# Small transformer: four attention layers, two MLPs and a final norm

A Trainium2 kernel in raw Bass, and a series of changes to it. Each change is traced through the code, then its result is given.

The kernel runs one 256-token sequence through four attention layers and two MLPs, with the activations kept on chip in `x`, `z` and `mix`. Weights stream through two slots and are split into a high and a low part, so that three matmul products stand for one full-precision product. Attention runs over numbered pairs of heads: the Pool engine stages q and k, PE transposes and multiplies, the Vector engine adds biases and takes row maxima, the Scalar engine exponentiates, and buffers and banks alternate with the parity of the pair. The sparse and latent layers run most of their pairs in hardware loops with register-valued semaphore targets. Each engine has its own instruction stream, and only counting semaphores such as `scores_done`, `probs_turned`, `roped` and `u_lo_done` order the engines and their pipelines.

## The inputs

The reference program's inputs, by name, type and shape:

~~~text
x: float32 [1, 256, 1024]
even_ln_g: float32 [1, 1024]
even_w_in: float32 [1, 1024, 4104]
even_w_out: float32 [1, 1024, 1024]
a_q_norm_g: float32 [1, 64]
a_k_norm_g: float32 [1, 64]
a_lambda_q1: float32 [1, 64]
a_lambda_k1: float32 [1, 64]
a_lambda_q2: float32 [1, 64]
a_lambda_k2: float32 [1, 64]
a_subln_g: float32 [1, 128]
b_q_norm_g: float32 [1, 64]
b_k_norm_g: float32 [1, 64]
b_forget_bias: float32 [1, 8]
odd_ln_g: float32 [1, 1024]
odd_w_in: float32 [1, 1024, 3328]
odd_w_out: float32 [1, 1024, 1024]
c_q_norm_g: float32 [1, 64]
c_k_norm_g: float32 [1, 64]
c_sinks: float32 [1, 8]
d_q_norm_g: float32 [1, 64]
d_k_norm_g: float32 [1, 64]
d_rel_bias: float32 [1, 8, 320]
positions_2: int32 [1, 256]
attn_norm_2: float32 [2, 1024]
mlp_norm_2: float32 [2, 1024]
a_w_in_2: float32 [1, 1024, 2120]
a_w_out_2: float32 [1, 1024, 1024]
b_w_in_2: float32 [1, 1024, 672]
b_q_norm_2: float32 [1, 384]
b_kv_norm_2: float32 [1, 256]
b_w_q_up_2: float32 [1, 384, 1536]
b_w_kv_up_2: float32 [1, 256, 2048]
b_w_out_2: float32 [1, 1024, 1024]
mlp_w_up_2: float32 [2, 1024, 4096]
mlp_w_down_2: float32 [2, 4096, 1024]
final_norm_2: float32 [1024]
~~~

## The kernel

This version passes the check below. Parts that the changes do not touch are left out, as marked.

~~~python
import math
from contextlib import ExitStack
import numpy as np
import concourse.bass as bass
from concourse import mybir
from concourse.alu_op_type import AluOpType as ALU
F32 = mybir.dt.float32
F32R = mybir.dt.float32r
I32 = mybir.dt.int32
ACT = mybir.ActivationFunctionType
AX = mybir.AxisListType
P = 128
SEQ = 256
T = SEQ // P
DM = 1024
KC = DM // P
HD = 64
EPS = 1e-6
MASKED = -1e30
HIDDEN = -3e38
TAKEN = -3.3e38
N_EVEN, N_ODD, N_DSA, N_MLA = 4104, 3328, 2120, 672
Q_LORA, KV_LORA, ROPE = 384, 256, 32
Q_UP, KV_UP = 1536, 2048
FF_BLOCKS = 8
TOPK = 64
BLOCK = 512
LAM_INIT = 0.8 - 0.6 * math.exp(0.0)
G_EVEN, G_ODD, G_DSA, G_MLA, G_MLP0, G_MLP1, G_QL, G_KVL, G_SUB, G_HEAD = 0, 8, 16, 24, 32, 40, 48, 51, 53, 54
GAIN_ROWS = G_HEAD + 8
R_LAM, R_FB, R_SINK, R_FREQ = 0, 256, 264, 272
ROW_PARAMS = R_FREQ + 24
def weight_units():
    units, first = [], {}
    def columns(stage, matrix, kind, start, end, width, kc=KC, split=1, row=0):
        first.setdefault(stage, len(units))
        for c in range(start, end, width):
            w = min(width, end - c)
            units.append((matrix, kind, row, kc, c, w, [(i * (w // split), w // split) for i in range(split)]))
# ... lines 40 to 48 left out
    def mlp(m):
        first[f"mlp{m}"] = len(units)
        for b in range(FF_BLOCKS + 1):
            if b < FF_BLOCKS:
                units.append((f"up{m}", "up", 0, KC, b * BLOCK, BLOCK, [(0, 256), (256, 256)]))
            if b:
                units.append((f"down{m}", "down", 4 * (b - 1), 4, 0, DM, [(0, DM)]))
# ... lines 56 to 63 left out
def program(nc, w, x_in, gain_rows, row_params, positions, rel_band, final_gain, out, upto=99):
# ... lines 65 to 83 left out
    def w_view(u):
        matrix, _, row, kc, c, n, _ = units[u]
        return w[matrix][row * P:(row + kc) * P, c:c + n].rearrange("(k p) n -> p k n", p=P)
    ctx = ExitStack()
    with ctx:
        def sb(name, shape, dt=F32):
            return ctx.enter_context(nc.sbuf_tensor(name, shape, dt))
        def sem(name):
            return ctx.enter_context(nc.semaphore(name))
        x = sb("x", [P, T, DM])
        raw = [sb(f"raw{i}", [P, 4096]) for i in range(2)]
        w_hi = [sb(f"w_hi{i}", [P, 4096], F32R) for i in range(2)]
        w_lo = [sb(f"w_lo{i}", [P, 4096], F32R) for i in range(2)]
        h_hi = sb("h_hi", [P, KC, SEQ], F32R)
        h_lo = sb("h_lo", [P, KC, SEQ], F32R)
        mix = sb("mix", [P, T, DM])
        ident = sb("ident", [P, P])
        chunked = sb("chunked", [P, SEQ])
        gcols = sb("gcols", [P, GAIN_ROWS])
        g_mix = sb("g_mix", [P, KC])
        g_qk = sb("g_qk", [P, 4])
        rowp = sb("rowp", [P, ROW_PARAMS])
        lam4 = sb("lam4", [P, 4])
        wait_carrier = sb("wait_carrier", [P, 1])
        lam_diff = sb("lam_diff", [P, 1])
        lam_dot = sb("lam_dot", [P, 2])
        eps = sb("eps", [P, 1])
        pos_i = sb("pos_i", [P, T], I32)
        pos = sb("pos", [P, T])
        angle = sb("angle", [P, T, 24])
        turns = sb("turns", [P, T, 24])
        cosine = sb("cosine", [P, T, 24])
        sine = sb("sine", [P, T, 24])
        R_WIDTH = [2, 64, 8, 2, 52, 2, 2, 2, 4, 2, 2]
        ms = [sb(f"ms{i}", [P, n]) for i, n in enumerate(R_WIDTH)]
        rstd = [sb(f"rstd{i}", [P, n]) for i, n in enumerate(R_WIDTH)]
        r_tmp = sb("r_tmp", [P, 64])
        r_log = sb("r_log", [P, 64])
        rstd_sq = [sb(f"rstd_sq{i}", [P, T]) for i in range(2)]
        both = ExitStack()
        with both:
            def sa(name, shape, dt=F32):
                return both.enter_context(nc.sbuf_tensor(name, shape, dt))
            z = sa("z", [P, T * N_EVEN])
            tab = sa("tab", [P, 4096])
# ... lines 129 to 145 left out
        with mlpb:
            def sm(name, shape, dt=F32):
                return mlpb.enter_context(nc.sbuf_tensor(name, shape, dt))
# ... lines 149 to 153 left out
        bank = [ctx.enter_context(nc.psum_tensor(f"bank{i}", [P, BLOCK], F32)) for i in range(8)]
# ... lines 155 to 171 left out
        act_order, dve_order, pool_order = sem("act_order"), sem("dve_order"), sem("pool_order")
        relu_done, sq_done, u_hi_done, u_lo_done = sem("relu_done"), sem("sq_done"), sem("u_hi_done"), sem("u_lo_done")
        staged, qk_turned, qk_ready = sem("staged"), sem("qk_turned"), sem("qk_ready")
        scores_done, max_done, probs_done = sem("scores_done"), sem("max_done"), sem("probs_done")
        diff_done, probs_turned, pt_act, pt_dve = sem("diff_done"), sem("probs_turned"), sem("pt_act"), sem("pt_dve")
        attended, heads_out = sem("attended"), sem("heads_out")
        raw_max_done, inv_done = sem("raw_max_done"), sem("inv_done")
        forget_in, forget_log, forget_ready = sem("forget_in"), sem("forget_log"), sem("forget_ready")
        cum_done, cum_ready, bias_ready = sem("cum_done"), sem("cum_ready"), sem("bias_ready")
        gate_exp = sem("gate_exp")
        roped, ki_staged, index_turned, index_ready = sem("roped"), sem("ki_staged"), sem("index_turned"), sem("index_ready")
        logits_done, logits_relu, logits_added = sem("logits_done"), sem("logits_relu"), sem("logits_added")
        mla_roped, kr_staged = sem("mla_roped"), sem("kr_staged")
        final_done = sem("final_done")
        TURNS = {"even": (8, gcols, G_EVEN), "even_mix": (8, g_mix, 0), "odd": (8, gcols, G_ODD), "odd_mix": (8, None, 0),
                 "dsa": (8, gcols, G_DSA), "dsa_mix": (8, None, 0), "mlp0": (8, gcols, G_MLP0), "mla": (8, gcols, G_MLA),
                 "latent": (5, gcols, G_QL), "mla_mix": (8, None, 0), "mlp1": (8, gcols, G_MLP1)}
        turn_base, n = {}, 0
# ... lines 190 to 192 left out
        X_READY = {"odd": (evac_dve, dve_after[first["even_out"] + 1]), "dsa": (evac_dve, dve_after[first["odd_out"] + 1]),
                   "mlp0": (evac_dve, dve_after[first["dsa_out"] + 1]), "mla": (x_ready, 1),
                   "mlp1": (evac_dve, dve_after[first["mla_out"] + 1]), "final": (x_ready, 2)}
        PAIRS = {"A": 0, "B": 4, "C": 8, "D": 12, "S": 16, "L": 24}
# ... lines 197 to 213 left out
        def wait_from(e, s, value):
            if not isinstance(value, int) or value > 0:
                e.wait_ge(s, value)
# ... lines 217 to 245 left out
        def split_lo(e, u, i=None, per=0):
            if u >= len(units):
                return
            slot, size = u % 2, units[u][3] * units[u][5]
            e.wait_ge(hi_split, u + 1 if i is None else i * per + (u + 1))
            e.tensor_tensor(w_lo[slot][:, 0:size], raw[slot][:, 0:size], w_hi[slot][:, 0:size].bitcast(F32),
                            ALU.subtract).then_inc(lo_split, 1)
        def turn_pe(e, name, src):
            chunks = TURNS[name][0]
            for c in range(chunks):
                for t in range(T):
                    last = e.transpose(bank[4 + c // 2][:, (c % 2) * SEQ + t * P:(c % 2) * SEQ + (t + 1) * P],
                                       src[:, t, c * P:(c + 1) * P], ident[:, :])
                if c % 2 or c == chunks - 1:
                    last.then_inc(turned, 1)
# ... lines 261 to 279 left out
        def wait_turned(e, name):
            e.wait_ge(lo_turned, turn_base[name] + (TURNS[name][0] + 1) // 2)
        def unit_pe(e, u, i=None, per=0, chunk0=0):
# ... lines 283 to 285 left out
            lo = w_lo[slot][:, 0:kc * n].rearrange("p (k n) -> p k n", k=kc)
            e.wait_ge(lo_split, u + 1 if i is None else i * per + (u + 1))
            for b, (c0, cn) in enumerate(parts):
                j = pair_of[u] + b
# ... lines 290 to 307 left out
        def mm_value(u, b, i, per):
            v = mm_after[u] - len(units[u][6]) + b + 1
            return v if i is None else i * (mm_after[u + per] - mm_after[u]) + v
        def unit_z_act(e, u, dst, scale, i=None, per=0):
            for b, (c0, cn) in enumerate(units[u][6]):
                j = pair_of[u] + b
                e.wait_ge(mm_done, mm_value(u, b, i, per))
                c = units[u][4] + c0 if i is None else i * (per * units[u][5]) + (units[u][4] + c0)
                e.activation(dst[:, 0, bass.ds(c, cn)], bank[2 * (j % 2)][:, 0:cn], ACT.Copy, scale=scale).then_inc(evac_act, 1)
        def unit_z_dve(e, u, dst, scale, i=None, per=0):
            for b, (c0, cn) in enumerate(units[u][6]):
                j = pair_of[u] + b
                e.wait_ge(mm_done, mm_value(u, b, i, per))
                c = units[u][4] + c0 if i is None else i * (per * units[u][5]) + (units[u][4] + c0)
                e.tensor_scalar(dst[:, 1, bass.ds(c, cn)], bank[2 * (j % 2) + 1][:, 0:cn], scale, None, ALU.mult).then_inc(evac_dve, 1)
        def unit_x_dve(e, u):
            j, c = pair_of[u], units[u][4]
            e.wait_ge(mm_done, mm_after[u])
            e.tensor_tensor(x[:, 0, c:c + BLOCK], bank[2 * (j % 2)][:, :], x[:, 0, c:c + BLOCK], ALU.add)
            e.tensor_tensor(x[:, 1, c:c + BLOCK], bank[2 * (j % 2) + 1][:, :], x[:, 1, c:c + BLOCK], ALU.add).then_inc(evac_dve, 1)
        class Order:
            def __init__(self, e, s):
                self.e, self.s, self.n = e, s, 0
            def after(self, ins):
                ins.then_inc(self.s, 1)
                self.n += 1
                self.e.wait_ge(self.s, self.n)
        def x_squares_act(e, r):
            for t in range(T):
                ins = e.activation(mix[:, t, :], x[:, t, :], ACT.Square, scale=DM ** -0.5, accum_out=ms[r][:, t:t + 1])
            ins.then_inc(ms_ready[r], 1)
        def guess_act(e, order, r, count=1):
            n = R_WIDTH[r]
            e.wait_ge(ms_ready[r], count)
            order.after(e.activation(r_log[:, 0:n], ms[r][:, :], ACT.Ln, bias=eps[:, 0:1]))
            e.activation(rstd[r][:, :], r_log[:, 0:n], ACT.Exp, scale=-0.5).then_inc(guess_ready[r], 1)
        def newton_dve(e, order, r, square=None):
# ... lines 345 to 350 left out
            order.after(e.tensor_scalar(tmp, tmp, -0.5, 1.5, ALU.mult, ALU.add))
            if square is None:
                e.tensor_tensor(y, y, tmp, ALU.mult).then_inc(rstd_ready[r], 1)
            else:
                order.after(e.tensor_tensor(y, y, tmp, ALU.mult))
                e.tensor_tensor(square, y, y, ALU.mult).then_inc(rstd_ready[r], 1)
        def plus(g, n):
            return g + n
        def stage_wait_pool(e, g):
            wait_from(e, qk_turned, plus(g, -1))
        def turn_qk_pe(e, g, p):
            e.wait_ge(staged, plus(g, 1))
            wait_from(e, qk_ready, plus(g, -1))
            for j, src in enumerate((qs[p], ks[p])):
                for t in range(T):
                    last = e.transpose(bank[p][:, (2 * j + t) * P:(2 * j + t + 1) * P], src[:, t * P:(t + 1) * P], ident[:, :])
            last.then_inc(qk_turned, 1)
        def turn_qk_mla_pe(e, g, p):
            e.wait_ge(staged, plus(g, 1))
            e.wait_ge(qk_ready, plus(g, 0))
            for j, src in enumerate((qs_mla[p], ks_mla[p])):
                for m in range(4):
                    last = e.transpose(bank[j][0:96, m * P:(m + 1) * P], src[:, m * 96:(m + 1) * 96], ident[:, :])
            last.then_inc(qk_turned, 1)
        def qk_evac_act(e, g, p, scale):
            e.wait_ge(qk_turned, plus(g, 1))
            wait_from(e, scores_done, plus(g, -1))
            e.activation(qkT[p][:, 0:256], bank[p][:, 0:256], ACT.Copy, scale=scale)
            e.activation(qkT[p][:, 256:512], bank[p][:, 256:512], ACT.Copy).then_inc(qk_ready, 1)
        def qk_evac_mla_act(e, g, p):
            e.wait_ge(qk_turned, plus(g, 1))
            wait_from(e, scores_done, plus(g, -1))
            e.activation(qkT[p][0:96, 0:512], bank[0][0:96, :], ACT.Copy)
            e.activation(qkT[p][0:96, 512:1024], bank[1][0:96, :], ACT.Copy).then_inc(qk_ready, 1)
        def scores_pe(e, g, p, mla=False):
            e.wait_ge(qk_ready, plus(g, 1))
            for c in range(2):
                dst = bank[2 + 2 * p + c]
                if mla:
                    q, k = qkT[p][0:96, c * 256:(c + 1) * 256], qkT[p][0:96, 512 + c * 256:512 + (c + 1) * 256]
                else:
                    q, k = qkT[p][c * HD:(c + 1) * HD, 0:256], qkT[p][c * HD:(c + 1) * HD, 256:512]
                e.matmul(dst[:, 0:256], q[:, P:2 * P], k, start=True, stop=True)
                last = e.matmul(dst[:, 256:384], q[:, 0:P], k[:, 0:P], start=True, stop=True)
            last.then_inc(scores_done, 1)
        def row_max_dve(e, g, p, biases, scale=1.0, sink=None):
            e.wait_ge(scores_done, plus(g, 1))
            wait_from(e, probs_turned, plus(g, -1))
            if not isinstance(g, int):
                e.memset(wait_carrier[:, :], 0.0)
            for c in range(2):
                b1, b0 = biases[c]
                s = bank[2 + 2 * p + c]
                for t, cols, b in ((1, slice(0, 256), b1), (0, slice(256, 384), b0)):
                    last = e.tensor_tensor_reduce(sc[p][c][:, cols], s[:, cols], b, 1.0, MASKED, ALU.add, ALU.max,
                                                  row_max[p][:, 2 * c + t:2 * c + t + 1])
            last.then_inc(raw_max_done, 1)
            e.wait_ge(raw_max_done, plus(g, 1))
            if sink is not None:
                e.scalar_tensor_tensor(out=neg_max[p][:, :].rearrange("p (c t) -> p c t", c=2), in0=row_max[p][:, :].rearrange("p (c t) -> p c t", c=2), scalar=1.0, in1=sink, op0=ALU.mult, op1=ALU.max)\
                    .then_inc(sink_max, 1)
                e.wait_ge(sink_max, 2 * (g - PAIRS["C"]) + 1)
                e.tensor_scalar(neg_max[p][:, :], neg_max[p][:, :], -scale, None, ALU.mult).then_inc(sink_max, 1)
                e.wait_ge(sink_max, 2 * (g - PAIRS["C"]) + 2)
                e.tensor_tensor(sink_e[p][:, :].rearrange("p (c t) -> p c t", c=2), neg_max[p][:, :].rearrange("p (c t) -> p c t", c=2),
                                sink, ALU.add).then_inc(max_done, 1)
            else:
                e.tensor_scalar(neg_max[p][:, :], row_max[p][:, :], -scale, None, ALU.mult).then_inc(max_done, 1)
        def probs_act(e, g, p, scale=1.0, sink=False):
            e.wait_ge(max_done, plus(g, 1))
            wait_from(e, heads_out, plus(g, -1))
# ... lines 422 to 429 left out
        def turn_probs_pe(e, g, p, ready, value, comps=2):
            e.wait_ge(ready, value)
            for c in range(comps):
                for m in range(3):
                    last = e.transpose(bank[2 + 2 * p + c][:, m * P:(m + 1) * P], sc[p][c][:, m * P:(m + 1) * P], ident[:, :])
            last.then_inc(probs_turned, 1)
        def pt_evac_dve(e, g, p):
            e.wait_ge(probs_turned, plus(g, 1))
            wait_from(e, attended, plus(g, -1))
            e.tensor_copy(pT[p][:, 0, :], bank[2 + 2 * p][:, 0:384]).then_inc(pt_dve, 1)
        def pt_evac_act(e, g, p):
            e.wait_ge(probs_turned, plus(g, 1))
            wait_from(e, attended, plus(g, -1))
            e.activation(pT[p][:, 1, :], bank[3 + 2 * p][:, 0:384], ACT.Copy).then_inc(pt_act, 1)
        def attend_pe(e, g, p, value, width=HD, comps=2):
            e.wait_ge(pt_dve, plus(g, 1))
            if comps == 2:
                e.wait_ge(pt_act, plus(g, 1) - PAIRS["B"])
            wait_from(e, heads_out, plus(g, -1))
            for c in range(comps):
# ... lines 450 to 457 left out
        def heads_out_dve(e, g, p, dst, sink=False):
            e.wait_ge(probs_done, plus(g, 1))
            if sink:
                e.tensor_tensor(row_sum[p][:, :], row_sum[p][:, :], sink_e[p][:, :], ALU.add).then_inc(sink_sum, 1)
                e.wait_ge(sink_sum, g - PAIRS["C"] + 1)
            e.reciprocal(inv_sum[p][:, :], row_sum[p][:, :]).then_inc(inv_done, 1)
            e.wait_ge(inv_done, plus(g, 1) - PAIRS["B"])
            e.wait_ge(attended, plus(g, 1))
            e.tensor_tensor(dst, bank[6 + p][:, 0:256].rearrange("p (c t d) -> p c t d", c=2, t=T),
# ... lines 467 to 469 left out
        def staging(buf):
            return buf[:, 0:256].rearrange("p (t c d) -> p t c d", t=T, c=2)
        def heads2(v, c0, step):
            if step == HD:
                return v[:, :, bass.ds(c0, 2 * HD)].rearrange("p t (c d) -> p t c d", c=2)
            return v[:, :, bass.ds(c0, 2 * step)].rearrange("p t (c s) -> p t c s", c=2)[:, :, :, 0:HD]
        def bcast64(a):
            return a.unsqueeze(3).to_broadcast([P, T, 2, HD])
# ... lines 478 to 489 left out
        def static_biases(kind, i):
            if kind == "A":
                return [(bias_a[:, i, :], bias_a[:, i, P:])] * 2
            if kind == "B":
                return [(bias_b[:, 2 * i + c, 0:256], bias_b[:, 2 * i + c, 256:384]) for c in range(2)]
            if kind == "C":
                return [(bias_c[:, i + 4 * c, :], bias_c[:, i + 4 * c, P:]) for c in range(2)]
            return [(bias_d[:, 2 * i + c, :], bias_d[:, 2 * i + c, P:]) for c in range(2)]
        def static_value(kind, i):
            if kind == "A":
                return lambda c, t: z_even[:, t, 1024 + 128 * i:1152 + 128 * i]
            if kind == "B":
                return lambda c, t: z_even[:, t, 3072 + 128 * i + 64 * c:3136 + 128 * i + 64 * c]
            if kind == "C":
                return lambda c, t: z_odd[:, t, 640 + 64 * c:704 + 64 * c]
            return lambda c, t: z_odd[:, t, 2304 + 128 * i + 64 * c:2368 + 128 * i + 64 * c]
        def static_out(kind, i):
            if kind == "B":
                v = mix[:, :, 512 + 128 * i:640 + 128 * i].rearrange("p t (c d) -> p c t d", c=2)
            elif kind == "C":
                v = mix[:, :, 0:512].rearrange("p t (c s) -> p c t s", c=2)[:, :, :, 64 * i:64 * i + 64]
            else:
                v = mix[:, :, 512 + 128 * i:640 + 128 * i].rearrange("p t (c d) -> p c t d", c=2)
            return v
        def static_pairs(kinds):
            return [(k, i, PAIRS[k] + i) for k in kinds for i in range(4)]
        def sparse_value(i):
            return lambda c, t: z_dsa[:, t, bass.ds((i >> 2) * HD + (1280 + 128 * c), HD)]
        def latent_value(i):
            return lambda c, t: kv_full[:, t, bass.ds(i * 256 + (128 * c + 64), HD)]
        block = ctx.enter_context(nc.Block())
        @block.sync
        def _(sp):
# ... lines 523 to 528 left out
            def stream(u0, count, trips=0, per=2):
                if trips:
                    with sp.Fori(0, trips) as i:
                        for j in range(per):
                            load_unit(sp, u0 + j, i, per)
                else:
                    for j in range(count):
                        load_unit(sp, u0 + j)
# ... lines 537 to 539 left out
            if upto >= 2:
                stream(first["odd_in"], 6, trips=3)
                sp.wait_ge(max_done, PAIRS["B"] + 4)
                sp.dma_start(tab[:, 2048:4096], rel_band.rearrange("p h j -> p (h j)")).then_inc(band_loaded, 16)
                stream(first["odd_out"], 3)
# ... lines 545 to 557 left out
            if upto >= 6:
                sp.wait_ge(heads_out, PAIRS["L"] + 8)
                sp.dma_start(g_final[:, :], final_gain.partition_broadcast(P)).then_inc(final_loaded, 16)
                for t in range(T):
                    sp.wait_ge(final_done, t + 1)
                    sp.dma_start(out[t * P:(t + 1) * P, :], mix[:, t, :]).then_inc(stored, 16)
            else:
                sp.wait_ge(*X_READY[{1: "odd", 2: "dsa", 3: "mlp0", 4: "mla", 5: "mlp1"}[upto]])
                for t in range(T):
                    sp.dma_start(out[t * P:(t + 1) * P, :], x[:, t, :]).then_inc(stored, 16)
            sp.wait_ge(stored, 32)
        @block.gpsimd
        def _(pool):
            order = Order(pool, pool_order)
            order.after(pool.memset(ident[:, :], 0.0))
            pool.affine_select(out=ident[:, :], in_=ident[:, :], compare_op=ALU.not_equal, fill=1.0, base=0,
                               pattern=[[-1, P]], channel_multiplier=1).then_inc(consts, 1)
            pool.memset(eps[:, :], EPS).then_inc(consts, 1)
            order.after(pool.memset(upper, 1.0))
            for t in range(T):
                order.after(pool.affine_select(out=upper[:, t, :], in_=upper[:, t, :], compare_op=ALU.is_ge, fill=0.0,
                                               base=-P * t, pattern=[[1, SEQ]], channel_multiplier=-1))
            order.after(pool.memset(causal, 0.0))
            order.after(pool.affine_select(out=causal, in_=causal, compare_op=ALU.is_ge, fill=MASKED, base=P,
                                           pattern=[[-1, SEQ]], channel_multiplier=1))
            order.after(pool.memset(chunked[:, :], 0.0))
            order.after(pool.memset(chunked[0:64, 192:256], MASKED))
            nd = sc[0][0][:, 0:256]
            order.after(pool.iota(nd, pattern=[[-1, SEQ]], base=P, channel_multiplier=1, allow_small_or_imprecise_dtypes=True))
            nd2 = sc[0][1][:, 0:256]
            order.after(pool.tensor_scalar(nd2, nd, 0.0, None, ALU.max))
# ... lines 589 to 594 left out
            def stage_static(kinds):
                for kind, i, g in static_pairs(kinds):
                    q, rq, k, rk = static_pair(kind, i)
                    if i == 0:
                        pool.wait_ge(rstd_ready[1 if kind in "AB" else 4], 1)
                    stage_wait_pool(pool, g)
                    pool.tensor_tensor(staging(qs[g % 2]), q, bcast64(rq), ALU.mult)
                    pool.tensor_tensor(staging(ks[g % 2]), k, bcast64(rk), ALU.mult).then_inc(staged, 1)
            stage_static("AB")
            if upto < 2:
                return
            pool.wait_ge(max_done, PAIRS["B"] + 4)
            pool.wait_ge(heads_out, PAIRS["B"] + 4)
            order.after(pool.iota(nd, pattern=[[-1, SEQ]], base=P, channel_multiplier=1, allow_small_or_imprecise_dtypes=True))
            order.after(pool.tensor_scalar(nd2, nd, 0.0, None, ALU.max))
            order.after(pool.tensor_scalar(nd, nd, 0.0, None, ALU.min))
            order.after(pool.tensor_tensor(nd, nd, nd2, ALU.subtract))
            order.after(pool.memset(nd[0:64, 192:256], MASKED))
            order.after(pool.memset(nd[64:128, 0:64], MASKED))
            for h in range(8):
                pool.tensor_scalar(bias_c[:, h, :], nd, 2.0 ** -(h + 1), None, ALU.mult).then_inc(tables, 1)
            pool.wait_ge(band_loaded, 16)
            pool.tensor_tensor(bias_d[:, :, :], bias_d[:, :, :], chunked[:, :].unsqueeze(1).to_broadcast([P, 8, SEQ]),
                               ALU.add).then_inc(tables, 1)
            stage_static("CD")
            if upto < 3:
                return
            pool.wait_ge(roped, 1)
            pool.wait_ge(qk_turned, PAIRS["S"])
            pool.tensor_copy(staging(ks[0]), z_dsa[:, :, 2048:2112].unsqueeze(2).to_broadcast([P, T, 2, HD])).then_inc(ki_staged, 1)
            pool.wait_ge(index_turned, 1)
            pool.wait_ge(roped, 2)
            def stage_sparse(g, p, i):
                stage_wait_pool(pool, g)
                pool.tensor_copy(staging(qs[p]), heads2(z_dsa, i * HD, 512))
                pool.tensor_copy(staging(ks[p]), heads2(z_dsa, (i >> 2) * HD + 1024, P)).then_inc(staged, 1)
            with pool.Fori(0, 4) as i:
                for j in range(2):
                    stage_sparse(i * 2 + (PAIRS["S"] + j), j, i * 2 + j)
            if upto < 5:
                return
            pool.wait_ge(mla_roped, 1)
            for p in range(2):
                kbuf = ks_mla[p].rearrange("p (c t d) -> p c t d", c=2, t=T)
                for c in range(2):
                    ins = pool.tensor_copy(kbuf[:, c, :, HD:96], z_mla[:, :, 640:672])
            ins.then_inc(kr_staged, 1)
            def stage_latent(g, p, i):
                stage_wait_pool(pool, g)
                for buf, full, step, n in ((qs_mla[p], q_full, 96, 96), (ks_mla[p], kv_full, 128, 64)):
                    dst = buf.rearrange("p (c t d) -> p c t d", c=2, t=T)[:, :, :, 0:n]
                    src = full[:, :, bass.ds(i * (2 * step), 2 * step)].rearrange("p t (c s) -> p c t s", c=2)[:, :, :, 0:n]
                    last = pool.tensor_copy(dst, src)
                last.then_inc(staged, 1)
            with pool.Fori(0, 4) as i:
                for j in range(2):
                    stage_latent(i * 2 + (PAIRS["L"] + j), j, i * 2 + j)
        @block.tensor
        def _(pe):
# ... lines 654 to 728 left out
            project(first["dsa_in"], 4, trips=2)
            pe.wait_ge(roped, 1)
            for i in range(4):
                for t in range(T):
# ... lines 733 to 746 left out
            pe.wait_ge(logits_relu, 8)
            def looped_attention(first_pair, value, mla):
                turn = turn_qk_mla_pe if mla else turn_qk_pe
                turn(pe, first_pair, 0)
                turn(pe, first_pair + 1, 1)
                scores_pe(pe, first_pair, 0, mla)
                def step(g, i, p, scores=True, turns=True):
                    if scores:
                        scores_pe(pe, plus(g, 1), 1 - p, mla)
                    if turns:
                        turn(pe, plus(g, 2), p)
                    turn_probs_pe(pe, g, p, probs_done, plus(g, 1))
                    attend_pe(pe, g, p, value(i))
# ... lines 760 to 764 left out
            looped_attention(PAIRS["S"], sparse_value, False)
            pe.wait_ge(heads_out, PAIRS["S"] + 8)
            turn_pe(pe, "dsa_mix", mix)
            wait_turned(pe, "dsa_mix")
# ... lines 769 to 771 left out
            def mlp(m):
# ... lines 773 to 776 left out
                def up(v, b, i=None):
                    slot = v % 2
                    hi = w_hi[slot][:, :].rearrange("p (k n) -> p k n", k=KC)
                    lo = w_lo[slot][:, :].rearrange("p (k n) -> p k n", k=KC)
                    pe.wait_ge(lo_split, v + 1 if i is None else i * 4 + (v + 1))
                    relus = 2 * FF_BLOCKS * m + 2 * (b - 1)
                    if i is not None or b >= 2:
                        pe.wait_ge(relu_done, relus if i is None else i * 4 + relus)
                    for f in range(4):
                        dst = bank[2 * (b % 2) + f // 2][:, (f % 2) * SEQ:(f % 2 + 1) * SEQ]
                        for k in range(KC):
                            wh, wl = hi[:, k, f * P:(f + 1) * P], lo[:, k, f * P:(f + 1) * P]
                            pe.matmul(dst, wh, h_hi[:, k, :], start=(k == 0), stop=False)
                            pe.matmul(dst, wh, h_lo[:, k, :], start=False, stop=False)
                            last = pe.matmul(dst, wl, h_hi[:, k, :], start=False, stop=(k == KC - 1))
                        if f % 2:
                            last.then_inc(mm_done, 1)
                def down(v, b, i=None, begins=False, ends=False):
                    slot = v % 2
                    hi = w_hi[slot][:, :].rearrange("p (k n) -> p k n", k=4)
                    lo = w_lo[slot][:, :].rearrange("p (k n) -> p k n", k=4)
                    pe.wait_ge(lo_split, v + 1 if i is None else i * 4 + (v + 1))
                    blocks_done = 2 * FF_BLOCKS * m + 2 * (b + 1)
                    pe.wait_ge(u_lo_done, blocks_done if i is None else i * 4 + blocks_done)
                    for c in range(4):
                        for t in range(T):
# ... lines 803 to 825 left out
            if upto < 5:
                return
            pe.wait_ge(*X_READY["mla"])
            turn_pe(pe, "mla", x)
            wait_turned(pe, "mla")
            project(first["mla_in_rest"], 2)
            u = first["q_up"]
# ... lines 833 to 839 left out
            looped_attention(PAIRS["L"], latent_value, True)
            pe.wait_ge(heads_out, PAIRS["L"] + 8)
            turn_pe(pe, "mla_mix", mix)
            wait_turned(pe, "mla_mix")
# ... lines 844 to 848 left out
        def _(act):
# ... lines 850 to 852 left out
            act.activation(sine[:, :, :], angle[:, :, :], ACT.Sin)
            act.activation(cosine[:, :, :], turns[:, :, :], ACT.Sin).then_inc(trig_ready, 1)
            act.wait_ge(lam_in, 1)
            act.activation(lam_dot[:, :], lam_dot[:, :], ACT.Exp).then_inc(lam_exp, 1)
# ... lines 857 to 874 left out
            def project_x(u0):
                for j in range(2):
                    split_hi(act, u0 + j + 1)
            def static_attention(kinds, scales):
                pairs = static_pairs(kinds)
                def out(kind, i, g):
                    if kind != "A":
                        pt_evac_act(act, g, g % 2)
# ... lines 883 to 910 left out
            static_attention("AB", lambda kind: g_qk[:, "ABCD".index(kind):"ABCD".index(kind) + 1])
            act.wait_ge(heads_out, PAIRS["B"] + 4)
            act.activation(z_even[:, :, 0:512], mix[:, :, 0:512], ACT.Square, scale=P ** -0.5).then_inc(squares_ready, 1)
            act.activation(z_even[:, :, 512:1024], z_even[:, :, 1536:2048], ACT.Exp, scale=-1.0)
# ... lines 915 to 933 left out
            static_attention("CD", lambda kind: g_qk[:, "ABCD".index(kind):"ABCD".index(kind) + 1])
            act.wait_ge(probs_turned, PAIRS["D"] + 4)
            act.activation(z_odd[:, :, 0:512], z_odd[:, :, 768:1280], ACT.Exp, scale=-1.0)
            act.activation(z_odd[:, :, 1280:1792], z_odd[:, :, 2816:3328], ACT.Exp, scale=-1.0).then_inc(gate_exp, 1)
# ... lines 938 to 942 left out
            act.wait_ge(*X_READY["dsa"])
            x_squares_act(act, 5)
            guess_act(act, order, 5)
            act.wait_ge(rstd_ready[5], 1)
            project(first["dsa_in_rest"], 1, z_dsa, rstd[5][:, 0:1])
            project(first["dsa_in"], 4, z_dsa, rstd[5][:, 0:1], trips=2)
            act.wait_ge(index_turned, 1)
            act.activation(qiT[:, 0:2, :], bank[4][:, :].rearrange("p (i q) -> p i q", i=2), ACT.Copy)
            act.activation(qiT[:, 2:4, :], bank[5][:, :].rearrange("p (i q) -> p i q", i=2), ACT.Copy)
            act.activation(kiT, bank[6][:, 0:256], ACT.Copy).then_inc(index_ready, 1)
            for h in range(8):
                act.wait_ge(logits_done, h + 1)
                if h >= 2:
                    act.wait_ge(logits_added, h - 1)
                act.activation(rl[:, h % 2, :], bank[h % 4][:, 0:384], ACT.Relu).then_inc(logits_relu, 1)
            def looped_attention(first_pair, mla, scale):
                evac = (lambda g, p: qk_evac_mla_act(act, g, p)) if mla else (lambda g, p: qk_evac_act(act, g, p, HD ** -0.5))
                evac(first_pair, 0)
                evac(first_pair + 1, 1)
                probs_act(act, first_pair, 0, scale)
                def step(g, p, turns=True, probs=True):
                    if turns:
                        evac(plus(g, 2), p)
                    pt_evac_act(act, g, p)
                    if probs:
                        probs_act(act, plus(g, 1), 1 - p, scale)
                with act.Fori(0, 3) as i:
                    for j in range(2):
                        step(i * 2 + (first_pair + j), j)
                step(first_pair + 6, 0, turns=False)
                step(first_pair + 7, 1, turns=False, probs=False)
            looped_attention(PAIRS["S"], False, 1.0)
            turn_act(act, "dsa_mix")
            project_x(first["dsa_out"])
            if upto < 4:
                return
            def mlp(m):
                r, u = (6, 9)[m], first[f"mlp{m}"]
                turn_act(act, f"mlp{m}")
                act.wait_ge(*X_READY[f"mlp{m}"])
                x_squares_act(act, r)
                guess_act(act, order, r)
                def up(v, b, i=None):
                    split_hi(act, v + 1, i, 4)
                    for j in range(2):
                        act.wait_ge(mm_done, mm_value(v, j, i, 4))
                        act.activation(relu[j][:, :], bank[2 * (b % 2) + j][:, :], ACT.Relu).then_inc(relu_done, 1)
                    for j in range(2):
                        done = 2 * FF_BLOCKS * m + 2 * b + j + 1
                        act.wait_ge(sq_done, done if i is None else i * 4 + done)
                        act.activation(u_hi[b % 2][:, 2 * j:2 * j + 2, :], sq[j][:, :].rearrange("p (f q) -> p f q", f=2),
                                       ACT.Copy).then_inc(u_hi_done, 1)
# ... lines 995 to 1008 left out
            if upto < 5:
                return
            turn_act(act, "mla")
            act.wait_ge(*X_READY["mla"])
            x_squares_act(act, 7)
            guess_act(act, order, 7)
# ... lines 1015 to 1028 left out
            project(first["kv_up"], 1, kv_full, rstd[8][:, 2:3])
            looped_attention(PAIRS["L"], True, 96 ** -0.5)
            turn_act(act, "mla_mix")
            project_x(first["mla_out"])
# ... lines 1033 to 1039 left out
        def _(dve):
# ... lines 1041 to 1047 left out
            magic = 1.5 * 2.0 ** 23
            order.after(dve.tensor_scalar(turns[:, :, :], angle[:, :, :], 1.0 / (2.0 * math.pi), magic, ALU.mult, ALU.add))
            order.after(dve.tensor_scalar(turns[:, :, :], turns[:, :, :], magic, None, ALU.subtract))
            c1 = 6.28125
# ... lines 1052 to 1058 left out
            order.after(dve.scalar_tensor_tensor(out=turns[:, :, :], in0=angle[:, :, :], scalar=-1.0, in1=angle[:, :, :],
                                                 op0=ALU.mult, op1=ALU.min))
            dve.tensor_scalar(turns[:, :, :], turns[:, :, :], math.pi / 2, None, ALU.add).then_inc(trig_in, 1)
            for j in range(2):
                ins = dve.tensor_tensor_reduce(r_tmp[:, 0:HD], rowp[:, R_LAM + 128 * j:R_LAM + 128 * j + HD],
# ... lines 1064 to 1093 left out
            def project_x(u0):
                for j in range(2):
                    split_lo(dve, u0 + j + 1)
                    unit_x_dve(dve, u0 + j)
            def static_attention(kinds):
                pairs = static_pairs(kinds)
                def maxima(kind, i, g):
                    sink = None
                    if kind == "C":
                        sink = rowp[:, R_SINK + i:R_SINK + i + 5:4].unsqueeze(2).to_broadcast([P, 2, T])
                    row_max_dve(dve, g, g % 2, static_biases(kind, i), sink=sink)
# ... lines 1105 to 1152 left out
            def group_sums(r, at, src, groups, width, squares):
                dve.wait_ge(squares_ready, squares)
                return dve.tensor_reduce(ms[r][:, at:at + T * groups].rearrange("p (t g) -> p t g", t=T),
                                         src.rearrange("p t (g d) -> p t g d", d=width), AX.X, ALU.add)
# ... lines 1157 to 1173 left out
            def gates(v, e0, g0, out_cols):
                e, gt = v[:, :, e0:e0 + 512], v[:, :, g0:g0 + 512]
                order.after(dve.tensor_scalar(e, e, 1.0, None, ALU.add))
                order.after(dve.reciprocal(e, e))
                order.after(dve.tensor_tensor(e, e, gt, ALU.mult))
                return dve.tensor_tensor(mix[:, :, out_cols], mix[:, :, out_cols], e, ALU.mult)
# ... lines 1180 to 1236 left out
            def rotated(v, lo, hi, width, at, rot):
                return v[:, :, lo:hi].rearrange("p t (h d) -> p t h d", d=width)[:, :, :, at:at + rot]
            rope([(rotated(z_dsa, 1536, 2112, HD, 0, 16), 0, 8, 0)]).then_inc(roped, 1)
            dve.tensor_scalar(wi[:, :, :], z_dsa[:, :, 2112:2120], (8 ** -0.5) * (HD ** -0.5), None, ALU.mult)
            rope([(rotated(z_dsa, 0, 1280, HD, 0, 16), 0, 8, 576)]).then_inc(roped, 1)
            halves = ((1, slice(0, 256)), (0, slice(256, 384)))
            for h in range(8):
# ... lines 1244 to 1266 left out
                def step(g, i, p, maxima=True):
                    if maxima:
                        row_max_dve(dve, plus(g, 1), 1 - p, biases, scale)
                    pt_evac_dve(dve, g, p)
                    heads_out_dve(dve, g, p, dst(i))
                with dve.Fori(0, 3) as i:
                    for j in range(2):
                        step(i * 2 + (first_pair + j), i * 2 + j, j)
                step(first_pair + 6, 6, 0)
                step(first_pair + 7, 7, 1, maxima=False)
            def sparse_out(i):
                return mix[:, :, :].rearrange("p t (c s) -> p c t s", c=2)[:, :, :, bass.ds(i * HD, HD)]
            def latent_out(i):
                return mix[:, :, bass.ds(i * P, P)].rearrange("p t (c d) -> p c t d", c=2)
            looped_attention(PAIRS["S"], [(bias_s[:, 0:256], bias_s[:, 256:384])] * 2, 1.0, sparse_out)
            turn_dve(dve, "dsa_mix")
            project_x(first["dsa_out"])
            if upto < 4:
                return
            def mlp(m):
                r, u = (6, 9)[m], first[f"mlp{m}"]
                turn_dve(dve, f"mlp{m}")
                newton_dve(dve, order, r, square=rstd_sq[m][:, :])
                def up(v, b, i=None):
                    split_lo(dve, v + 1, i, 4)
                    base = 2 * FF_BLOCKS * m + 2 * b
                    if base > 0:
                        dve.wait_ge(u_lo_done, base if i is None else i * 4 + base)
                    for j in range(2):
                        dve.wait_ge(relu_done, base + j + 1 if i is None else i * 4 + (base + j + 1))
                        dve.tensor_tensor(sq[j][:, :], relu[j][:, :], relu[j][:, :], ALU.mult).then_inc(sq_done, 1)
                    for j in range(2):
                        dve.wait_ge(u_hi_done, base + j + 1 if i is None else i * 4 + (base + j + 1))
                        dve.tensor_tensor(u_lo[b % 2][:, 2 * j:2 * j + 2, :], sq[j][:, :].rearrange("p (f q) -> p f q", f=2),
                                          u_hi[b % 2][:, 2 * j:2 * j + 2, :].bitcast(F32), ALU.subtract).then_inc(u_lo_done, 1)
                up(u, 0)
                up(u + 1, 1)
                split_lo(dve, u + 3)
                up(u + 3, 2)
                split_lo(dve, u + 5)
                with dve.Fori(0, 2) as i:
                    up(u + 5, 3, i)
                    split_lo(dve, u + 7, i, 4)
                    up(u + 7, 4, i)
                    split_lo(dve, u + 9, i, 4)
                up(u + 13, 7)
                split_lo(dve, u + 15)
                split_lo(dve, u + 16)
                dve.wait_ge(mm_done, mm_after[u + 15])
# ... lines 1316 to 1323 left out
            if upto < 5:
                return
            turn_dve(dve, "mla")
            newton_dve(dve, order, 7)
            dve.wait_ge(rstd_ready[7], 1)
# ... lines 1329 to 1343 left out
            last.then_inc(mla_roped, 1)
            looped_attention(PAIRS["L"], [(chunked[:, :], chunked[:, P:])] * 2, 96 ** -0.5, latent_out)
            turn_dve(dve, "mla_mix")
            project_x(first["mla_out"])
# ... lines 1348 to 1356 left out
WEIGHTS = {"even_in": "even_w_in", "even_out": "even_w_out", "odd_in": "odd_w_in", "odd_out": "odd_w_out",
           "dsa_in": "a_w_in_2", "dsa_out": "a_w_out_2", "mla_in": "b_w_in_2", "q_up": "b_w_q_up_2",
           "kv_up": "b_w_kv_up_2", "mla_out": "b_w_out_2"}
def kernel(**inputs):
# ... lines 1361 to 1382 left out
    aps = {k: nc.dram_tensor(f"in_{k}", v.shape, mybir.dt.from_np(v.dtype), kind="ExternalInput").ap() for k, v in arrays.items()}
    out = nc.dram_tensor("out", (SEQ, DM), F32, kind="ExternalOutput").ap()
# ... lines 1385 to 1388 left out
~~~

## The check

Each version is built for the chip and then run in the instruction-level simulator with its race detector on. The run must end, and the outputs must be finite and agree with the reference within bounds. A version can fail by a data race (a PSUM bank conflict among them), a semaphore race, a deadlock, NaN or inf, wrong values, a read of memory that it has not written, or a refusal by the build. The simulator fills memory that was never written with NaN and refuses most reads of bytes that still belong to an earlier tile.

## Change 1, to the kernel above

~~~diff
--- before.py
+++ after.py
@@ -623,7 +623,6 @@
             pool.wait_ge(qk_turned, PAIRS["S"])
             pool.tensor_copy(staging(ks[0]), z_dsa[:, :, 2048:2112].unsqueeze(2).to_broadcast([P, T, 2, HD])).then_inc(ki_staged, 1)
             pool.wait_ge(index_turned, 1)
-            pool.wait_ge(roped, 2)
             def stage_sparse(g, p, i):
                 stage_wait_pool(pool, g)
                 pool.tensor_copy(staging(qs[p]), heads2(z_dsa, i * HD, 512))
~~~

The change removes the Pool engine's wait for `roped` to reach 2, which stood between its wait on `index_turned` and the `stage_sparse` loop. Two things are to be checked: whether the second `rope` has finished writing columns 0 to 1280 of `z_dsa` before `stage_sparse` copies from them, and whether the transposes that read `qs` and `ks` have finished before `stage_sparse` overwrites those buffers.

Columns 0 to 1280 of `z_dsa` are rotated by the second call, `rope([(rotated(z_dsa, 0, 1280, HD, 0, 16), 0, 8, 576)]).then_inc(roped, 1)`. It covers the first 16 columns of 20 heads of 64, and it raises `roped` from 1 to 2. The first `stage_sparse`, with i = 0, copies columns 0 to 63 and 512 to 575 into `qs[0]`, so it reads rotated columns.

Pool's remaining waits are `roped` at 1, `qk_turned` at 16 and `index_turned` at 1, and `stage_wait_pool` for pair 16 asks for `qk_turned` at 15. `index_turned` comes from PE behind `pe.wait_ge(roped, 1)`, which the first `rope` meets. None of these counts needs the second `rope`, so Pool can copy `z_dsa` while the Vector engine still writes it.

For `qs` and `ks`, `qk_turned` at 16 closes the transposes of pairs 0 to 15, and `index_turned` covers the key staged in `ks[0]`. Later, pair g waits for g - 1, the count that pair g - 2 brings. That place holds; the unsynchronized read of `z_dsa` is a data race.

Verdict: it fails with a data race.

Result: the version failed with a data race.

~~~text
RaceCondition: Single-core race (core 0)
READ(z) without proper synchronization with prior op WRITE(z) which is DVE instruction #429, but this READ is only synchronized with DVE instructions through #423.
Prior Instruction I-6406 : DVE TensorTensor wait:S[dve_order]>=67 out=[dt.float32@z_set:[[8208, 128], [2120, 2], [64, 20], [1, 8]]] in=[dt.float32@mix_set+576:[[2048, 128], [1, 320]], dt.float32@mix_set+896:[[2048, 128], [1, 320]]] op=AluOpType.subtract 
Current Instruction I-405 :  PL TensorCopy out=[dt.float32@qs0_set:[[256, 128], [1, 256]]] in=[dt.float32@z_set:R[Pool_tmp_410][[8208, 128], [2120, 2], [512, 2], [1, 64]]] 
~~~

## Change 2, to the kernel above

~~~diff
--- before.py
+++ after.py
@@ -396,8 +396,6 @@
         def row_max_dve(e, g, p, biases, scale=1.0, sink=None):
             e.wait_ge(scores_done, plus(g, 1))
             wait_from(e, probs_turned, plus(g, -1))
-            if not isinstance(g, int):
-                e.memset(wait_carrier[:, :], 0.0)
             for c in range(2):
                 b1, b0 = biases[c]
                 s = bank[2 + 2 * p + c]
~~~

The change removes from `row_max_dve` the memset of `wait_carrier` that ran after the two opening waits whenever `g` was a loop value. Two things are to be checked: whether the register-valued waits on `scores_done` and `probs_turned` can be built and still hold back the first `tensor_tensor_reduce`, and whether the writes to `sc` and `row_max` stay ordered after their earlier readers without the memset.

`row_max_dve` begins with `e.wait_ge(scores_done, plus(g, 1))` and `wait_from(e, probs_turned, plus(g, -1))`. For a loop value both become register-valued waits. The same `step` calls `pt_evac_dve`, where two register-valued waits, on `probs_turned` and `attended`, stand directly before a `tensor_copy` on this engine, so the form already builds without an instruction between. The waits remain on the Vector queue, and the first `tensor_tensor_reduce` cannot start before the counts g + 1 and g - 1.

`sc[p][c]` and `row_max[p]` were last used in attention by pair g - 2, which has the same parity. PE transposes that pair's `sc` behind `probs_done` and then adds its 1, bringing `probs_turned` to g - 1. The `tensor_scalar` that read `row_max[p]` raised `max_done`, and `probs_act` waits for that count before the probabilities exist, so it too lies behind `probs_turned` at g - 1.

The memset touched only `wait_carrier`, which none of these instructions reads. No order depended on it.

Verdict: it passes the check.

Result: the version passed the check.

## Change 3, to the kernel above

~~~diff
--- before.py
+++ after.py
@@ -384,6 +384,9 @@
             e.activation(qkT[p][0:96, 512:1024], bank[1][0:96, :], ACT.Copy).then_inc(qk_ready, 1)
         def scores_pe(e, g, p, mla=False):
             e.wait_ge(qk_ready, plus(g, 1))
+            wait_from(e, pt_dve, plus(g, -1))
+            if mla or not isinstance(g, int) or g >= PAIRS["B"] + 2:
+                e.wait_ge(pt_act, plus(g, -1) - PAIRS["B"])
             for c in range(2):
                 dst = bank[2 + 2 * p + c]
                 if mla:
~~~

The change makes `scores_pe` wait on `pt_dve`, and from `PAIRS["B"] + 2` onward also on `pt_act`, before its matmuls. Two things are to be checked: whether every evacuation waited for can finish without PE work that comes after that `scores_pe` call, and whether the targets `plus(g, -1)` and `plus(g, -1) - PAIRS["B"]` match the increments made up to pair `g - 2`.

The evacuations read columns 0 to 384 of `bank[2 + 2 * p + c]`, and `scores_pe` for the next pair of that parity overwrites them. In the loops, `step` for pair g calls `scores_pe` for g + 1 after the previous step's `attend_pe` for g - 1. That call already waited for `pt_dve` at g and `pt_act` at g - 4, exactly the new targets for g + 1. The kernel above is free of races without these waits, so for static pairs too the evacuation reads of pair g - 2 are finished before pair g's matmuls overwrite the banks. They need no later PE work, and no circle can form.

`pt_dve` counts every pair, so pair g - 2 brings it to g - 1; for g of 0 and 1 `wait_from` drops the targets -1 and 0. `pt_act` starts at pair 4 because of `if kind != "A":`, so pair g - 2 brings it to g - 5, which is `plus(g, -1) - PAIRS["B"]`. The first use, g = 6, asks for 1, and pair 16 asks for 15 and 11. Every target is reached.

Verdict: it passes the check.

Result: the version passed the check.
